# A change to a kernel

A Trainium2 kernel in raw Bass. Each change is traced through the code before it is run; then its result is given, and at the end why.

## The inputs

From the reference program:

~~~python
D_MODEL = 1024
BATCH = 1
SEQ = 256
DEPTH = 2
DEC_BATCH = 8
DEC_SEQ = 1
PAST_LEN = 1024
PAGE_SIZE = 128
N_HEADS = 8
N_KV_HEADS = 2
GROUP = N_HEADS // N_KV_HEADS
HEAD_DIM = 64
WINDOW = 128
ATTN_BLOCK = 128
ROPE_THETA = 10000.0
DN_HEADS = 4
DN_DK = 128
DN_DV = 128
CONV_W = 4
DN_CHUNK = 64
D_FF = 2816
EPS = 1e-6
ATTN_Q = N_HEADS * HEAD_DIM
ATTN_KV = N_KV_HEADS * HEAD_DIM
DN_QK = DN_HEADS * DN_DK
DN_V = DN_HEADS * DN_DV
CONV_DIM = 2 * DN_QK + DN_V
SPLIT_SIZES = (ATTN_Q, ATTN_KV, ATTN_KV, CONV_DIM, DN_V, DN_HEADS, DN_HEADS, D_MODEL, D_MODEL)
IN_COLS = sum(SPLIT_SIZES)
kernel_name = "hybrid_swa_sink_gated_deltanet_macaron_step"
_drawn_inputs = setup_inputs
def setup_inputs(seed: int = 0) -> dict:
    key = jax.random.key(seed)
    ks = jax.random.split(key, 24)
    nrm = jax.random.normal
    f32 = jnp.float32
    dt = jnp.exp(jax.random.uniform(ks[14], (DEPTH, DN_HEADS), minval=math.log(1e-3), maxval=math.log(1e-1)))
    return {
        "x_prompt": nrm(ks[0], (BATCH, SEQ, D_MODEL), f32),
        "x_sample": nrm(ks[1], (DEC_BATCH, DEC_SEQ, D_MODEL), f32),
        "cache_swa_k": nrm(ks[2], (DEPTH, DEC_BATCH, WINDOW, N_KV_HEADS, HEAD_DIM), f32),
        "cache_swa_v": nrm(ks[3], (DEPTH, DEC_BATCH, WINDOW, N_KV_HEADS, HEAD_DIM), f32),
        "state_dn": 0.05 * nrm(ks[4], (DEPTH, DEC_BATCH, DN_HEADS, DN_DK, DN_DV), f32),
        "state_conv": nrm(ks[5], (DEPTH, DEC_BATCH, CONV_W - 1, CONV_DIM), f32),
        "ffn1_norm": 1.0 + 0.02 * nrm(ks[6], (DEPTH, D_MODEL), f32),
        "ffn1_w_gate_up": nrm(ks[7], (DEPTH, D_MODEL, 2 * D_FF), f32) * D_MODEL ** -0.5,
        "ffn1_w_down": nrm(ks[8], (DEPTH, D_FF, D_MODEL), f32) * D_FF ** -0.5,
        "mix_norm": 1.0 + 0.02 * nrm(ks[9], (DEPTH, D_MODEL), f32),
        "w_in": nrm(ks[10], (DEPTH, D_MODEL, IN_COLS), f32) * D_MODEL ** -0.5,
        "q_norm": 1.0 + 0.02 * nrm(ks[11], (DEPTH, HEAD_DIM), f32),
        "k_norm": 1.0 + 0.02 * nrm(ks[12], (DEPTH, HEAD_DIM), f32),
        "attn_sinks": 0.5 * nrm(ks[13], (DEPTH, N_HEADS), f32),
        "conv_w": nrm(ks[15], (DEPTH, CONV_W, CONV_DIM), f32) * CONV_W ** -0.5,
        "dn_A_log": jnp.log(jax.random.uniform(ks[16], (DEPTH, DN_HEADS), minval=1.0, maxval=16.0)),
        "dn_dt_bias": dt + jnp.log(-jnp.expm1(-dt)),
        "dn_out_norm": 1.0 + 0.02 * nrm(ks[17], (DEPTH, DN_DV), f32),
        "w_attn_o": nrm(ks[18], (DEPTH, ATTN_Q, D_MODEL), f32) * ATTN_Q ** -0.5,
        "w_dn_o": nrm(ks[19], (DEPTH, DN_V, D_MODEL), f32) * DN_V ** -0.5,
        "w_out": nrm(ks[20], (DEPTH, D_MODEL, D_MODEL), f32) * D_MODEL ** -0.5,
        "ffn2_norm": 1.0 + 0.02 * nrm(ks[21], (DEPTH, D_MODEL), f32),
        "ffn2_w_gate_up": nrm(ks[22], (DEPTH, D_MODEL, 2 * D_FF), f32) * D_MODEL ** -0.5,
        "ffn2_w_down": nrm(ks[23], (DEPTH, D_FF, D_MODEL), f32) * D_FF ** -0.5,
    }
def setup_inputs(seed=0):
    import zlib
    import numpy as np
    out = dict(_drawn_inputs(seed))
    spreads = {}
    factors = {'ffn1_norm': 3.927,
     'q_norm': 31.858,
     'k_norm': 8.68,
     'attn_sinks': 56.016,
     'dn_out_norm': 28.328,
     'ffn2_norm': 5.007}
    for name, (base, spread) in spreads.items():
        noise = np.random.default_rng([zlib.crc32(name.encode()), seed]).standard_normal(out[name].shape)
        drawn = base * np.exp(spread * noise) if base else spread * noise
        out[name] = __import__('jax').numpy.asarray(drawn.astype(out[name].dtype))
    for name, factor in factors.items():
        out[name] = (out[name] * factor).astype(out[name].dtype)
    return out
~~~

## The kernel

This version passes the check below. Parts that the changes do not touch are left out, as marked.

~~~python
from contextlib import ExitStack
import numpy as np
import concourse.bass as bass
from concourse import mybir
F32 = mybir.dt.float32
F32R = mybir.dt.float32r
ACT = mybir.ActivationFunctionType
ALU = mybir.AluOpType
AX = mybir.AxisListType
P = 128
DEPTH, D_MODEL, D_FF = 2, 1024, 2816
T, B = 256, 8
N = T + B
PAST_LEN, WINDOW = 1024, 128
N_HEADS, N_KV, HEAD_DIM = 8, 2, 64
GROUP = N_HEADS // N_KV
H, DK, CONV_W = 4, 128, 4
EPS = 1e-6
# ... lines 19 to 52 left out
C_DT = C_ALOG + 4
NPAR = C_DT + 4
K_ID, K_ONES, K_LE, K_GT, K_PERM, K_BLK2 = 0, 128, 256, 384, 512, 640
# ... lines 56 to 62 left out
NCON = K_MROW + 32
class Signal:
    def __init__(self, sem, per_layer, before=0):
        self.sem, self.per_layer, self.before = sem, per_layer, before
    def at(self, layer, n):
        return layer * self.per_layer + (self.before + n)
class Steps:
    def __init__(self, sem, name, plan):
        self.sem, self.n = sem, 0
        self.seen = plan.setdefault(name, {})
    def mark(self, *name):
# ... lines 74 to 79 stand in the diff
    c = np.zeros((P, NCON), np.float32)
    i = np.arange(P)
    c[:, K_ID:K_ID + P] = np.eye(P)
    c[:, K_ONES:K_ONES + P] = 1
    c[:, K_LE:K_LE + P] = i[:, None] <= i[None]
    c[:, K_GT:K_GT + P] = i[:, None] > i[None]
    half = HEAD_DIM // 2
    for m in range(P):
        k = m + half if m % HEAD_DIM < half else m - half
        c[k, K_PERM + m] = -1.0 if m % HEAD_DIM < half else 1.0
        c[m, K_BLK2 + m // HEAD_DIM] = 1
    pos = np.concatenate([np.arange(T), np.full(B, PAST_LEN)]).astype(np.float32)
# ... lines 92 to 96 left out
    for lv in range(1, 7):
        s = 2 ** lv
        j = np.array([b * 2 * s + e for b in range(P // (2 * s)) for e in range(s)])
        c[:, K_LEV + 64 * (lv - 1):K_LEV + 64 * lv] = (i[:, None] // (2 * s) == j[None] // (2 * s)) & (i[:, None] % (2 * s) >= s)
# ... lines 101 to 167 left out
def build(nc, stream, xT, params, consts, outs, ins, plan):
    ctx = ExitStack()
    with ctx:
# ... lines 171 to 183 left out
        con = place("con", NCON)
        par_all = place("par_all", DEPTH * NPAR)
        par = place("par", NPAR)
# ... lines 187 to 197 left out
        banks = [ctx.enter_context(nc.psum_tensor(f"bank{i}", [P, 512], F32)) for i in range(8)]
# ... lines 199 to 203 left out
        def sig(name, per_layer, before=0):
# ... lines 205 to 214 left out
        par_ready = sig("par_ready", 1)
# ... lines 216 to 464 left out
        M = [{n: place("m0" + n, 512) for n in names},
             {n: place("m1" + n, 512, at=craw_at + 512 * i) for i, n in enumerate(names)}]
# ... lines 467 to 487 left out
        qvar, rqa = place("qvar", 16), place("rqa", 16)
        svar, srst = place("svar", 1), place("srst", 1)
# ... lines 490 to 492 left out
        prod, qsq = place("prod", 64), place("qsq", 64)
# ... lines 494 to 500 left out
        pe_ba, pe_dn, pe_at, pe_sd = steps("pe_ba"), steps("pe_dn"), steps("pe_at"), steps("pe_sd")
        v_ba, v_conv, v_dn, v_at, v_sd = steps("v_ba"), steps("v_conv"), steps("v_dn"), steps("v_at"), steps("v_sd")
        a_ba, a_conv, a_dn, a_at, a_sd = steps("a_ba"), steps("a_conv"), steps("a_dn"), steps("a_at"), steps("a_sd")
        g_mix = steps("g_mix")
        v_gate, a_gate = steps("v_gate"), steps("a_gate")
        pe_ad, v_ad, a_ad = steps("pe_ad"), steps("v_ad"), steps("a_ad")
# ... lines 507 to 513 left out
        TE, VE, SE, GE = nc.tensor, nc.vector, nc.scalar, nc.gpsimd
        one_col = con[:, K_ONES:K_ONES + 1]
# ... lines 516 to 523 left out
        def hd4(t):
            return t.rearrange("p (h d) -> p h d", h=4)
        def hs(t, h):
            return t[:, h * P:(h + 1) * P]
# ... lines 528 to 544 left out
        def tok(c):
            return slice(c * P, (c + 1) * P)
        BA_, B7 = banks[6], banks[7]
        CB = [(banks[2], banks[3]), (banks[4], banks[5])]
# ... lines 549 to 681 left out
                    GE.tensor_tensor(pa, pa, pb, ALU.add).then_inc(g_mix.sem, g_mix.mark("add", tap))
                    GE.wait_ge(g_mix.sem, g_mix.at(L, "add", tap))
# ... lines 684 to 702 left out
                SE.wait_ge(pe_dn.sem, pe_dn.at(L, "stats", "k"))
# ... lines 704 to 714 left out
        def pe_stats(L, grp, n):
            o, c, h = {"k": 400, "q": 440}[grp], n // 4, n % 4
            s3 = sq4.rearrange("p (h t) -> p h t", h=4)
# ... lines 718 to 724 left out
                          stop=True).then_inc(pe_dn.sem, pe_dn.mark("stats", grp))
        def dve_stats(L, grp):
            o = {"k": 0, "q": 40}[grp]
            VE.wait_ge(pe_dn.sem, pe_dn.at(L, "stats", grp))
# ... lines 729 to 806 left out
        def dve_A(L, c):
            VE.wait_ge(pe_dn.sem, pe_dn.at(L, "kk", c))
            VE.wait_ge(v_dn.sem, v_dn.at(L, "E", c))
            for h in range(H):
                VE.scalar_tensor_tensor(out=hs(M[c]["Y"], h), in0=hs(CB[c][0], h), scalar=bet[:, 4 * c + h:4 * c + h + 1],
                                        in1=hs(M[c]["P"], h), op0=ALU.mult, op1=ALU.mult).then_inc(v_dn.sem, v_dn.mark("A", c, h))
        def pe_B(L, c):
            pe_turn(L, c, lambda h: hs(M[c]["Y"], h), CB[c][1], "B", (v_dn, ("A", c, 3)))
        def act_B(L, c):
            SE.wait_ge(pe_dn.sem, pe_dn.at(L, "B", c))
            SE.copy(M[c]["B"][:, :], CB[c][1][:, :]).then_inc(a_dn.sem, a_dn.mark("B", c))
        def dve_U0(L, c):
            VE.wait_ge(a_dn.sem, a_dn.at(L, "B", c))
            VE.tensor_tensor(hd4(M[c]["U"][:, :]), hd4(M[c]["B"][:, :]), bcm(con[:, K_M0:K_M0 + P], 4),
                             ALU.mult).then_inc(v_dn.sem, v_dn.mark("U00", c))
            VE.wait_ge(v_dn.sem, v_dn.at(L, "U00", c))
            VE.tensor_tensor(hd4(M[c]["U"][:, :]), bcm(ident, 4), hd4(M[c]["U"][:, :]),
                             ALU.subtract).then_inc(v_dn.sem, v_dn.mark("U0", c))
        def pe_T0(L, c):
            TE.wait_ge(a_dn.sem, a_dn.at(L, "B", c))
            pe_turn(L, c, lambda h: hs(M[c]["U"], h), CB[c][1], "T0", (v_dn, ("U0", c)))
        def act_T0(L, c):
            SE.wait_ge(pe_dn.sem, pe_dn.at(L, "T0", c))
            SE.copy(M[c]["T"][:, :], CB[c][1][:, :]).then_inc(a_dn.sem, a_dn.mark("T0", c))
        def even(t, h, s):
            return hs(t, h).rearrange("p (n two e) -> p n two e", two=2, e=s)[:, :, 0]
        def pe_Y(L, c, lv):
            if lv == 1:
                TE.wait_ge(a_dn.sem, a_dn.at(L, "T0", c))
            else:
                TE.wait_ge(a_dn.sem, a_dn.at(L, "U", c, lv - 1))
            for h in range(H):
                mm = TE.matmul(CB[c][0][:, 64 * h:64 * h + 64], hs(M[c]["B"], h), even(M[c]["T"], h, 2 ** lv),
                               start=True, stop=True)
            mm.then_inc(pe_dn.sem, pe_dn.mark("Y", c, lv))
        def dve_Y(L, c, lv):
            VE.wait_ge(pe_dn.sem, pe_dn.at(L, "Y", c, lv))
            VE.tensor_tensor(hd4(M[c]["Y"][:, 0:256]), hd4(CB[c][0][:, 0:256]),
                             bcm(con[:, K_LEV + 64 * (lv - 1):K_LEV + 64 * lv], 4),
                             ALU.mult).then_inc(v_dn.sem, v_dn.mark("Y", c, lv))
        def pe_Z(L, c, lv):
            TE.wait_ge(v_dn.sem, v_dn.at(L, "Y", c, lv))
# ... lines 849 to 859 stand in the diff
                             ALU.subtract).then_inc(v_dn.sem, v_dn.mark("T", c, lv))
        def pe_U(L, c, lv):
            pe_turn(L, c, lambda h: hs(M[c]["T"], h), CB[c][0], f"U{lv}", (v_dn, ("T", c, lv)))
        def act_U(L, c, lv):
            SE.wait_ge(pe_dn.sem, pe_dn.at(L, f"U{lv}", c))
            SE.copy(M[c]["U"][:, :], CB[c][0][:, :]).then_inc(a_dn.sem, a_dn.mark("U", c, lv))
        QKB = BA_
        def pe_qk_product(L, c):
            TE.wait_ge(v_conv.sem, v_conv.at(L, "silu", 1))
            TE.wait_ge(a_dn.sem, a_dn.at(L, "kT", c))
            if c:
                TE.wait_ge(a_dn.sem, a_dn.at(L, "PT", 0))
            else:
                TE.wait_ge(a_at.sem, a_at.at(L, "vtok"))
            for h in range(H):
                mm = TE.matmul(hs(QKB, h), cvt("q", h)[:, tok(c)], hs(kTd(c), h), start=True, stop=True)
            mm.then_inc(pe_dn.sem, pe_dn.mark("qk", c))
        def dve_qk(L, c):
            VE.wait_ge(pe_dn.sem, pe_dn.at(L, "qk", c))
            VE.wait_ge(v_dn.sem, v_dn.at(L, "rq"))
            for h in range(H):
                VE.scalar_tensor_tensor(out=hs(M[c]["P"], h), in0=hs(QKB, h), scalar=rkq[:, 40 + 4 * c + h:41 + 4 * c + h],
                                        in1=hs(M[c]["P"], h), op0=ALU.mult, op1=ALU.mult).then_inc(v_dn.sem, v_dn.mark("P", c, h))
        def pe_PT(L, c):
            pe_turn(L, c, lambda h: hs(M[c]["P"], h), QKB, "PT", (v_dn, ("P", c, 3)))
        def act_PT(L, c):
            SE.wait_ge(pe_dn.sem, pe_dn.at(L, "PT", c))
            SE.copy(M[c]["P"][:, :], QKB[:, :]).then_inc(a_dn.sem, a_dn.mark("PT", c))
        def pe_v_turn(L, c):
            TE.wait_ge(v_dn.sem, v_dn.at(L, "T", c, 6))
            pe_turn(L, c, lambda h: cvt("v", h)[:, tok(c)], CB[c][1], "v tok", (v_conv, ("silu", 2)))
        def dve_bV(L, c):
            VE.wait_ge(pe_dn.sem, pe_dn.at(L, "v tok", c))
# ... lines 893 to 907 stand in the diff
            for h in range(H):
                mm = TE.matmul(hs(CB[1][1], h), hs(M[1]["T"], h), hs(M[1]["U"], h), start=True, stop=True)
            mm.then_inc(pe_dn.sem, pe_dn.mark("wT"))
        def act_u0(L):
            SE.wait_ge(pe_dn.sem, pe_dn.at(L, "u0"))
            SE.copy(M[0]["K"][:, :], CB[0][0][:, :]).then_inc(a_dn.sem, a_dn.mark("u0"))
            SE.wait_ge(pe_dn.sem, pe_dn.at(L, "wT"))
            SE.activation(M[0]["T"][:, :], CB[1][1][:, :], ACT.Copy, scale=-1.0).then_inc(a_dn.sem, a_dn.mark("wT"))
        def pe_S1(L):
            TE.wait_ge(a_dn.sem, a_dn.at(L, "u0"))
            for h in range(H):
                mm = TE.matmul(hs(CB[0][0], h), hs(M[0]["Y"], h), hs(M[0]["K"], h), start=True, stop=True)
            mm.then_inc(pe_dn.sem, pe_dn.mark("S1"))
            for h in range(H):
                mm = TE.matmul(hs(CB[0][1], h), hs(M[0]["P"], h), hs(M[0]["K"], h), start=True, stop=True)
            mm.then_inc(pe_dn.sem, pe_dn.mark("o0"))
        def act_S1(L):
            SE.wait_ge(pe_dn.sem, pe_dn.at(L, "S1"))
            SE.copy(M[0]["U"][:, :], CB[0][0][:, :]).then_inc(a_dn.sem, a_dn.mark("S1"))
        def dve_o0(L):
            VE.wait_ge(pe_dn.sem, pe_dn.at(L, "o0"))
            VE.tensor_copy(M[0]["B"][:, :], CB[0][1][:, :]).then_inc(v_dn.sem, v_dn.mark("o", 0))
        def pe_u1(L):
            TE.wait_ge(a_dn.sem, a_dn.at(L, "S1"))
            for h in range(H):
                TE.matmul(hs(CB[1][0], h), hs(M[1]["U"], h), hs(M[1]["B"], h), start=True, stop=False)
                mm = TE.matmul(hs(CB[1][0], h), hs(M[0]["T"], h), hs(M[0]["U"], h), start=False, stop=True)
            mm.then_inc(pe_dn.sem, pe_dn.mark("u1"))
            for h in range(H):
                mm = TE.matmul(hs(CB[1][1], h), cvt("q", h)[:, tok(1)], hs(M[0]["U"], h), start=True, stop=True)
            mm.then_inc(pe_dn.sem, pe_dn.mark("qS"))
        def act_u1(L):
            SE.wait_ge(pe_dn.sem, pe_dn.at(L, "u1"))
            SE.copy(M[1]["K"][:, :], CB[1][0][:, :]).then_inc(a_dn.sem, a_dn.mark("u1"))
# ... lines 942 to 945 left out
        def pe_o1(L):
            TE.wait_ge(a_dn.sem, a_dn.at(L, "u1"))
# ... lines 948 to 1060 left out
        def dve_k_back(L):
            VE.wait_ge(pe_at.sem, pe_at.at(L, "kT"))
            VE.tensor_copy(kT[:, :], B7[:, 0:N]).then_inc(v_at.sem, v_at.mark("kT"))
        def pe_v_turn_att(L):
            TE.wait_ge(win_free.sem, win_free.at(L, at_tile(13)))
            TE.wait_ge(v_at.sem, v_at.at(L, "ktok"))
            for b, (c0, c1, _, p1) in enumerate(BLK):
                mm = turn(BA_[0:p1, b * P:(b + 1) * P], av[:, c0:c1])
            mm.then_inc(pe_at.sem, pe_at.mark("v tok"))
        def act_v_tok(L):
            SE.wait_ge(pe_at.sem, pe_at.at(L, "v tok"))
            SE.copy(vtok[:, 0:2 * P], BA_[:, 0:2 * P]).then_inc(a_at.sem, a_at.mark("vtok0"))
            SE.copy(vtok[0:B, 2 * P:3 * P], BA_[0:B, 2 * P:3 * P]).then_inc(a_at.sem, a_at.mark("vtok"))
        def act_q_sq(L, t):
            SE.wait_ge(win_free.sem, win_free.at(L, at_tile(14 + t)))
            if t == 0:
                SE.wait_ge(pe_dn.sem, pe_dn.at(L, "stats", "q"))
            SE.activation(sq4[:, t * N:(t + 1) * N], tile_of(aq, t), ACT.Square).then_inc(a_at.sem, a_at.mark("q sq", t))
        def pe_q_rope(L, t):
# ... lines 1080 to 1084 left out
            TE.matmul(B7[:, 0:N], con[:, K_PERM:K_PERM + P], tile_of(aq, t), start=True,
                      stop=True).then_inc(pe_at.sem, pe_at.mark("q rot", t))
        def dve_q_rope(L, t):
            VE.wait_ge(pe_at.sem, pe_at.at(L, "q rot", t))
            VE.wait_ge(v_at.sem, v_at.at(L, "rope", "k" if t == 0 else t - 1))
            VE.wait_ge(a_at.sem, a_at.at(L, "q sq", t))
            dve_rope(L, tile_of(aq, t), tile_of(aq, t), C_QW, C_QWR, t)
        def fence(L, mm, name):
            mm.then_inc(pe_at.sem, pe_at.mark(name))
            TE.wait_ge(pe_at.sem, pe_at.at(L, name))
        def dve_q_sq(L):
            VE.wait_ge(a_at.sem, a_at.at(L, "q sq", 3))
            for kv in range(2):
                half = slice(64 * kv, 64 * kv + 64)
                VE.tensor_copy(qsq[half, 32 * kv:32 * kv + 32].rearrange("p (t b) -> p t b", t=4),
                               sq4.rearrange("p (h t) -> p h t", h=4)[half, :, T:N]).then_inc(v_at.sem, v_at.mark("q sq", kv))
        def pe_q_stats(L, n):
# ... lines 1102 to 1118 stand in the diff
                VE.tensor_copy(qsq[half, 32 * kv:32 * kv + 32].rearrange("p (t b) -> p t b", t=4),
                               aq[:, :].rearrange("p (t n) -> p t n", t=4)[half, :, T:N]).then_inc(v_at.sem, v_at.mark("q both", kv))
            for kv in range(2):
                half = slice(64 * kv, 64 * kv + 64)
                VE.tensor_tensor(prod[half, 32 * kv:32 * kv + 32].rearrange("p (t b) -> p t b", t=4),
                                 aq[:, :].rearrange("p (t n) -> p t n", t=4)[half, :, T:N], bcm(kT[half, T:N], 4),
                                 ALU.mult).then_inc(v_at.sem, v_at.mark("prod", kv))
            VE.wait_ge(g_mix.sem, g_mix.at(L, "q rsqrt"))
            VE.tensor_scalar(rqa[:, :], rqa[:, :], HEAD_DIM ** -0.5, None, ALU.mult).then_inc(v_at.sem, v_at.mark("rqa"))
        def pool_q(L):
            GE.wait_ge(v_at.sem, v_at.at(L, "svar"))
            GE.tensor_tensor(rqa[:, :], qvar[:, :], mhalf[:, 0:16], ALU.pow).then_inc(g_mix.sem, g_mix.mark("q rsqrt"))
# ... lines 1131 to 1136 stand in the diff
            if b == B - 1:
                TE.wait_ge(v_at.sem, v_at.at(L, "prod", 1))
                TE.matmul(BA_[0:64, 64:65], prod[:, :], one_col, start=True, stop=True).then_inc(pe_at.sem, pe_at.mark("s scores"))
        def dve_s_scores(L):
            VE.wait_ge(pe_at.sem, pe_at.at(L, "s scores"))
            VE.tensor_copy(sT[:, :], BA_[:, 0:64]).then_inc(v_at.sem, v_at.mark("sT"))
            VE.wait_ge(g_mix.sem, g_mix.at(L, "s rsqrt"))
            VE.tensor_scalar(sl[0:64, P:P + 1], BA_[0:64, 64:65], srst[0:64, :], HEAD_DIM ** -0.5, ALU.mult,
                             ALU.mult).then_inc(v_at.sem, v_at.mark("s new"))
        def pe_s_turn(L):
            TE.wait_ge(v_at.sem, v_at.at(L, "s new"))
            turn(BA_[0:64, P:2 * P], sT[:, :]).then_inc(pe_at.sem, pe_at.mark("s turn"))
        def dve_s_soft(L):
            VE.wait_ge(pe_at.sem, pe_at.at(L, "s turn"))
            VE.tensor_scalar(sl[0:64, 0:P], BA_[0:64, P:2 * P], srst[0:64, :], HEAD_DIM ** -0.5, ALU.mult,
# ... lines 1152 to 1155 left out
            VE.tensor_scalar(snm[0:64, :], smax[0:64, :], par[0:64, C_SINKROW:C_SINKROW + 1], -1.0, ALU.max,
                             ALU.mult).then_inc(v_at.sem, v_at.mark("snm"))
        def act_s_soft(L):
            SE.wait_ge(v_at.sem, v_at.at(L, "snm"))
            SE.activation(sl[0:64, 0:P + 1], sl[0:64, 0:P + 1], ACT.Exp, bias=snm[0:64, :],
                          accum_out=sden[0:64, :]).then_inc(a_at.sem, a_at.mark("s exp"))
            SE.activation(sesk[0:64, :], par[0:64, C_SINKROW:C_SINKROW + 1], ACT.Exp,
                          bias=snm[0:64, :]).then_inc(a_at.sem, a_at.mark("s sink"))
        def dve_s_probs(L):
            VE.wait_ge(a_at.sem, a_at.at(L, "s sink"))
            VE.tensor_tensor(sden[0:64, :], sden[0:64, :], sesk[0:64, :], ALU.add).then_inc(v_at.sem, v_at.mark("sden"))
# ... lines 1167 to 1311 left out
        def dve_delta(L, r):
# ... lines 1313 to 1322 left out
            VE.scalar_tensor_tensor(out=d.rearrange("p (h b) -> p h b", h=2), in0=v2, scalar=0.5,
                                    in1=d.rearrange("p (h b) -> p h b", h=2), op0=ALU.mult,
                                    op1=ALU.subtract).then_inc(v_sd.sem, v_sd.mark("v-", r))
            VE.wait_ge(v_sd.sem, v_sd.at(L, "v-", r))
            VE.tensor_tensor(d, d, bt_, ALU.mult).then_inc(v_sd.sem, v_sd.mark("delta", r))
            VE.wait_ge(v_sd.sem, v_sd.at(L, "delta", r))
            VE.tensor_tensor(col16(osq, r), col16(qkb, r), d, ALU.mult).then_inc(v_sd.sem, v_sd.mark("qk d", r))
            VE.wait_ge(v_sd.sem, v_sd.at(L, "qk d", r))
            VE.tensor_tensor(t, t, col16(osq, r), ALU.add).then_inc(v_sd.sem, v_sd.mark("o", r))
            if r:
                VE.wait_ge(v_sd.sem, v_sd.at(L, "o", 1))
                VE.tensor_tensor(osq[:, :], tmp32[:, :], tmp32[:, :], ALU.mult).then_inc(v_sd.sem, v_sd.mark("o sq"))
        def pe_rows(L, r):
            TE.wait_ge(v_sd.sem, v_sd.at(L, "delta", r))
            if r:
                TE.wait_ge(a_sd.sem, a_sd.at(L, "rows", 0))
            for j in range(2):
                s = 8 * (2 * r + j)
                turn(hs(banks[2][0:B, :], j), dlt[:, s:s + B])
                mm = turn(hs(banks[2][0:B, :], 2 + j), kq2[:, s:s + B])
            mm.then_inc(pe_sd.sem, pe_sd.mark("rows", r))
        def act_rows(L, r):
            SE.wait_ge(pe_sd.sem, pe_sd.at(L, "rows", r))
            if r:
                SE.wait_ge(d_kv.sem, d_kv.at(L, 64))
            SE.copy((rows0, rows1)[r][0:B, :], banks[2][0:B, :]).then_inc(a_sd.sem, a_sd.mark("rows", r))
        def drow(h):
            return (smx, otok)[h % 2][0:B, 0:B * P]
        def dve_drow(L, h):
            VE.wait_ge(a_sd.sem, a_sd.at(L, "rows", 0))
            VE.wait_ge(pe_at.sem, pe_at.at(L, "oT", 1) if h else pe_at.at(L, "pv", 7))
            d = rows0[0:B, P * h:P * h + P]
            VE.tensor_tensor(drow(h).rearrange("p (b e) -> p b e", b=B), bcm(d, B), bc(con[0:B, K_ID:K_ID + B], P),
                             ALU.mult).then_inc(v_sd.sem, v_sd.mark("drow", h))
        def act_drow(L, h):
            if h == 2:
                SE.wait_ge(a_sd.sem, a_sd.at(L, "rows", 1))
            SE.wait_ge(pe_sd.sem, pe_sd.at(L, "outer", h - 2))
            for b in range(B):
# ... lines 1362 to 1378 stand in the diff
            if h == 3:
                TE.wait_ge(v_sd.sem, v_sd.at(L, "S", 1, 7))
            krow = (rows0, rows1)[r][0:B, P * (2 + j):P * (3 + j)]
            for n in range(2):
                mm = TE.matmul(outer_banks(h)[n][:, :], krow, drow(h)[:, 512 * n:512 * n + 512], start=True, stop=True)
            mm.then_inc(pe_sd.sem, pe_sd.mark("outer", h))
        def dve_state(L, h):
            VE.wait_ge(pe_sd.sem, pe_sd.at(L, "outer", h))
            for b in range(B):
                s = 8 * h + b
                VE.scalar_tensor_tensor(out=state(h, b), in0=state(h, b), scalar=abc[:, s:s + 1],
                                        in1=hs(outer_banks(h)[b // 4], b % 4), op0=ALU.mult,
                                        op1=ALU.add).then_inc(v_sd.sem, v_sd.mark("S", h, b))
        def act_state_out(L, h):
            SE.wait_ge(v_sd.sem, v_sd.at(L, "S", h, 7))
# ... lines 1394 to 1396 left out
        def pe_onorm(L):
            TE.wait_ge(v_sd.sem, v_sd.at(L, "o sq"))
            TE.matmul(banks[3][0:32, 128:129], osq[:, :], one_col, start=True, stop=True).then_inc(pe_sd.sem, pe_sd.mark("oss"))
        def dve_onorm_sample(L):
            VE.wait_ge(pe_sd.sem, pe_sd.at(L, "oss"))
            VE.tensor_scalar(osv[0:32, 0:1], banks[3][0:32, 128:129], 1.0 / DK, EPS, ALU.mult, ALU.add).then_inc(v_sd.sem, v_sd.mark("osv"))
        def pool_onorm_sample(L):
            GE.wait_ge(v_sd.sem, v_sd.at(L, "osv"))
            GE.tensor_tensor(osr[0:32, 0:1], osv[0:32, 0:1], mhalf[0:32, 0:1], ALU.pow).then_inc(g_mix.sem, g_mix.mark("osr"))
        def dve_o_diag(L):
            VE.wait_ge(g_mix.sem, g_mix.at(L, "osr"))
            VE.tensor_scalar(dgs[0:32, 0:32], con[0:32, K_ID:K_ID + 32], osr[0:32, 0:1], None,
                             ALU.mult).then_inc(v_sd.sem, v_sd.mark("o diag"))
        def pe_o_spread(L):
            TE.wait_ge(v_at.sem, v_at.at(L, "oal", 1))
            TE.wait_ge(v_sd.sem, v_sd.at(L, "o diag"))
            TE.matmul(banks[7][:, 0:32], con[0:32, K_ONES:K_ONES + P], dgs[0:32, 0:32], start=True,
                      stop=True).then_inc(pe_sd.sem, pe_sd.mark("o spread"))
        def dve_od_sample(L):
            VE.wait_ge(pe_sd.sem, pe_sd.at(L, "o spread"))
            VE.tensor_tensor(tmp32[:, :], tmp32[:, :], banks[7][:, 0:32], ALU.mult).then_inc(v_sd.sem, v_sd.mark("on"))
            VE.wait_ge(v_sd.sem, v_sd.at(L, "on"))
# ... lines 1419 to 1421 left out
        def pe_branches(L, m, branch):
# ... lines 1423 to 1437 left out
            else:
                mm.then_inc(pe_ad.sem, pe_ad.mark(branch, m))
        def dve_branches(L, m):
            ga, gd = tile_of(gt, 2 * m), tile_of(gt, 2 * m + 1)
            VE.wait_ge(a_gate.sem, a_gate.at(L, "gate", m))
            VE.wait_ge(pe_ad.sem, pe_ad.at(L, "a", m))
            VE.scalar_tensor_tensor(out=ga, in0=ga, scalar=1.0, in1=banks[m % 2][:, 0:N], op0=ALU.add,
                                    op1=ALU.mult).then_inc(v_ad.sem, v_ad.mark("a", m))
            if m % 2:
                VE.wait_ge(w_used.sem, w_used.at(L, U_AD + m // 2 + 1))
            else:
                VE.wait_ge(pe_ad.sem, pe_ad.at(L, "d", m))
            VE.scalar_tensor_tensor(out=gd, in0=gd, scalar=1.0, in1=banks[6 + m % 2][:, 0:N], op0=ALU.add,
                                    op1=ALU.mult).then_inc(v_ad.sem, v_ad.mark("d", m))
            VE.wait_ge(v_ad.sem, v_ad.at(L, "d", m))
            VE.tensor_tensor(ga, ga, gd, ALU.add).then_inc(v_ad.sem, v_ad.mark("mix", m))
        def act_branches(L, m):
            SE.wait_ge(v_ad.sem, v_ad.at(L, "mix", m))
            SE.copy(tile_of(mixh, m), tile_of(gt, 2 * m)).then_inc(a_ad.sem, a_ad.mark("mixh", m))
        def dve_mix_tail(L, m):
            VE.wait_ge(a_ad.sem, a_ad.at(L, "mixh", m))
            VE.tensor_tensor(mixl(m), tile_of(gt, 2 * m), tile_of(mixh, m).bitcast(F32),
                             ALU.subtract).then_inc(v_ad.sem, v_ad.mark("mixl", m))
        def pe_out(L, m):
# ... lines 1462 to 1464 left out
            if m < 2:
                TE.wait_ge(v_ad.sem, v_ad.at(L, "d", 7) if m else v_ad.at(L, "a", 6))
            else:
                TE.wait_ge(x_done.sem, x_done.at(L, 8 + m - 1))
            for k in range(KT):
                if m == 0:
                    TE.wait_ge(v_ad.sem, v_ad.at(L, "mixl", k))
# ... lines 1472 to 1478 stand in the diff
            if s == 13:
                pe_decay(L, 0)
            if s == 17:
                pe_k_turn(L, 0)
            if s == 19:
                pe_decays(L)
            if s == 20:
                pe_kT(L, 0)
# ... lines 1487 to 1493 stand in the diff
            if s == 28:
# ... lines 1495 to 1500 stand in the diff
                pe_qk_product(L, 0)
            if s == 31:
                pe_kT(L, 1)
            if s == 32:
                pe_kk(L, 1)
# ... lines 1506 to 1518 stand in the diff
                pe_sample_spread(L)
            if s == 47:
                pe_s_turn(L)
# ... lines 1522 to 1544 left out
                pe_o1(L)
            if s == 66:
                pe_rows(L, 0)
            if s == 65:
# ... lines 1549 to 1559 stand in the diff
                pe_k_rope(L)
            if s == 25:
                pe_k_turn_att(L)
            if s == 34:
# ... lines 1564 to 1575 stand in the diff
                    (dve_Y, dve_Z)[(s - s0) % 3](L, c, (s - s0) // 3 + 1)
        def dve_slot(L, s):
            if s == 5:
                dve_ba(L)
# ... lines 1580 to 1608 left out
                dve_kn(L, 1)
            if s == 32:
                dve_A(L, 1)
                dve_q_rope(L, 0)
# ... lines 1613 to 1619 stand in the diff
            if s == 41:
                dve_q_stats(L)
            if s == 46:
# ... lines 1623 to 1674 left out
                dve_od(L)
            if s == 31:
                dve_stats(L, "q")
            if s == 23:
# ... lines 1679 to 1690 stand in the diff
            if s == 7:
                act_ba_ln(L)
            if s == 9:
                act_ba_sample(L)
# ... lines 1695 to 1701 left out
            if s == 20:
                act_kT(L, 0)
            if s in (11, 25, 41):
                act_stage(L, (11, 25, 41).index(s))
# ... lines 1706 to 1712 stand in the diff
            if s == 28:
# ... lines 1714 to 1731 stand in the diff
            if s == 47:
                act_s_soft(L)
            for p in range(4):
                if s == 52 + 5 * p:
# ... lines 1736 to 1756 left out
                act_states_in(L, 1)
            if s == 66:
                act_s2_out(L)
                act_rows(L, 0)
# ... lines 1761 to 1767 stand in the diff
                act_od(L)
            if s == 42:
                act_conv(L, 2)
            if s == 22:
                act_k_sq(L)
# ... lines 1773 to 1784 stand in the diff
            if s == 17:
                pool_stats(L, "k")
            if s == 32:
                pool_stats_sample(L, "k")
# ... lines 1789 to 1803 left out
        def act_stage(L, g):
            SE.copy(stp[:, 12 * g:12 * g + 12].rearrange("p (c t) -> p c t", c=4), craw4(g)[:, :, T:T + 3])
            SE.copy(sts[:, 32 * g:32 * g + 32].rearrange("p (c b) -> p c b", c=4),
                    craw4(g)[:, :, T + 3:CW]).then_inc(a_conv.sem, a_conv.mark("stage", g))
        def act_conv_out(L):
            SE.wait_ge(a_conv.sem, a_conv.at(L, "stage", 2))
            SE.dma_start(outs["convp"][L, :, :], stp[:, :]).then_inc(d_conv.sem, 16)
            SE.dma_start(outs["convs"][L, :, 24 * B:36 * B], sts[:, :]).then_inc(d_conv.sem, 16)
        def act_kv_out(L):
            SE.wait_ge(v_at.sem, v_at.at(L, "ktok"))
            SE.wait_ge(a_at.sem, a_at.at(L, "vtok"))
            for name, t in (("k", ktok), ("v", vtok)):
                SE.dma_start(outs[name + "p"][L, :, :], t[:, P:2 * P]).then_inc(d_kv.sem, 16)
                SE.dma_start(outs[name + "s"][L, :, WINDOW - 1, :], t[0:B, 2 * P:3 * P]).then_inc(d_kv.sem, 16)
        def act_states_in(L, r):
            if r == 0:
                SE.wait_ge(pe_at.sem, pe_at.at(L, "s pv"))
# ... lines 1821 to 1938 left out
        def _(sp):
# ... lines 1940 to 1946 left out
            sp.dma_start(par_all[:, :], params).then_inc(par_in, 16)
# ... lines 1948 to 1950 left out
            sp.dma_start(con[:, 0:K_LE], consts[:, 0:K_LE]).then_inc(ones_in, 16)
            load(1, 1, None)
            sp.dma_start(con[:, K_LE:NCON], consts[:, K_LE:NCON]).then_inc(consts_in, 16)
            load(2, 2, None)
            with sp.Fori(1, STREAM // RING) as i:
# ... lines 1956 to 1966 left out
        def _(pool):
# ... lines 1968 to 1975 left out
            for name in ("k", "v"):
                for l in range(DEPTH):
                    pool.dma_start(outs[name + "s"][l, :, 0:WINDOW - 1, :], ins[name + "cache"][l, :, 1:WINDOW, :]
# ... lines 1979 to 1985 stand in the diff
        @block.scalar
        def _(act):
            act.wait_ge(w_loaded[0], 16)
            nc.scalar.copy(slot(whi, 0), slot(raw, 0)).then_inc(w_head.sem, 1)
            act.wait_ge(par_in, 16)
            for m in range(KT):
                if m % (KT // 2) == 0:
                    act.wait_ge(x_in[m // (KT // 2)], 16)
                nc.scalar.activation(tile_of(xh, m), tile_of(x, m), ACT.Copy,
# ... lines 1995 to 2001 stand in the diff
                act_down(L, 0)
                act_mix(L)
                act_out_done(L)
                act_gate_up(L, 1)
                act_down(L, 1)
# ... lines 2007 to 2013 stand in the diff
                pe_gate_up(L, 1)
                pe_down(L, 1)
        @block.vector
        def _(dve):
# ... lines 2018 to 2022 left out
            nc.vector.memset(qsq[:, :], 0.0).then_inc(ready0, 1)
# ... lines 2024 to 2033 left out
            for m in range(KT):
# ... lines 2035 to 2037 left out
                nc.vector.scalar_tensor_tensor(out=tile_of(xl, m), in0=tile_of(x, m), scalar=par_all[:, C_N1 + m:C_N1 + m + 1],
                                               in1=tile_of(xh, m).bitcast(F32), op0=ALU.mult,
                                               op1=ALU.subtract).then_inc(xl_done.sem, 1)
                if m:
                    dve.wait_ge(acc_done.sem, m)
                dve.wait_ge(sq_done.sem, m + 1)
# ... lines 2044 to 2053 stand in the diff
                dve_mix(L)
                dve_gate_up(L, 1)
                dve_down(L, 1)
def kernel(**inputs):
# ... lines 2058 to 2063 left out
    arrays = {
        "stream": host_stream(a),
        "xT": tokens.T.reshape(KT, P, N).transpose(1, 0, 2).reshape(P, KT * N).copy(),
# ... lines 2067 to 2099 left out
~~~

## The check

Each version is built for the chip and then run in the instruction-level simulator with its race detector on. The run must end, and the outputs must be finite and agree with the reference within bounds. A version can fail by a data race, a semaphore race, a deadlock, NaN or inf, wrong values, a read of memory that it has not written, or a refusal by the build. The simulator fills memory that was never written with NaN and refuses most reads of bytes that still belong to an earlier tile. The race detector takes semaphore waits and drains, with what follows from them, as order. Queue order serves between TensorE's matmuls and transposes, except in the row-tile case below; on another engine it does not order a compute instruction's write after an earlier compute instruction's read, whatever the distance. It also counts as data races, when nothing orders them, two engines on one PSUM bank and 32-partition quadrant, reads included; two matmuls from different row tiles of one tiling mode into one bank and quadrant; and two Pool instructions in which different Q7 cores both read or both write the same 16 partitions, the cores being counted from each operand's start partition. A wait on an engine's compute instruction covers its earlier compute instructions. Most reads of SBUF or PSUM bytes last written under another tensor's name are refused, padding included.

## Change 1, to the kernel above

~~~diff
--- before.py
+++ after.py
@@ -74,6 +74,8 @@
         self.n += 1
         self.seen[name] = self.n
         return 1
+    def layer(self):
+        self.n = 0
     def at(self, layer, *name):
         return layer * max(self.seen.values(), default=1) + self.seen.get(name, 1)
 def host_constants():
@@ -849,11 +851,19 @@
             if lv > 1:
                 TE.wait_ge(a_dn.sem, a_dn.at(L, "U", c, lv - 1))
             for h in range(H):
-                mm = TE.matmul(CB[c][1][:, 64 * h:64 * h + 64], hs(M[c]["U"], h), M[c]["Y"][:, 64 * h:64 * h + 64],
-                               start=True, stop=True)
+                if lv == 6:
+                    mm = TE.matmul(CB[c][1][0:64, 64 * h:64 * h + 64], M[c]["Y"][:, 64 * h:64 * h + 64],
+                                   hs(M[c]["U"], h)[:, 64:128], start=True, stop=True)
+                else:
+                    mm = TE.matmul(CB[c][1][:, 64 * h:64 * h + 64], hs(M[c]["U"], h), M[c]["Y"][:, 64 * h:64 * h + 64],
+                                   start=True, stop=True)
             mm.then_inc(pe_dn.sem, pe_dn.mark("Z", c, lv))
         def dve_Z(L, c, lv):
             VE.wait_ge(pe_dn.sem, pe_dn.at(L, "Z", c, lv))
+            if lv == 6:
+                t = hd4(M[c]["U"][0:64, :])[:, :, 64:128]
+                VE.tensor_tensor(t, t, hd4(CB[c][1][0:64, 0:256]), ALU.subtract).then_inc(v_dn.sem, v_dn.mark("T", c, lv))
+                return
             s = 2 ** lv
             t = M[c]["T"][:, :].rearrange("p (n two e) -> p n two e", two=2, e=s)[:, :, 0]
             VE.tensor_tensor(t, t, CB[c][1][:, 0:256].rearrange("p (n e) -> p n e", e=s),
@@ -893,15 +903,15 @@
             VE.tensor_tensor(hd4(M[c]["B"][:, :]), hd4(CB[c][1][:, :]), bc(hbs[:, 4 * c:4 * c + 4], P),
                              ALU.mult).then_inc(v_dn.sem, v_dn.mark("bV", c))
             if c:
-                VE.wait_ge(pe_dn.sem, pe_dn.at(L, "U6", c))
+                VE.wait_ge(pe_dn.sem, pe_dn.at(L, "Z", c, 6))
                 VE.tensor_tensor(hd4(M[c]["T"][:, :]), hd4(M[c]["K"][:, :]), bc(kbs[:, 4 * c:4 * c + 4], P),
                                  ALU.mult).then_inc(v_dn.sem, v_dn.mark("Kb"))
             VE.tensor_tensor(hd4(M[c]["Y"][:, :]), hd4(M[c]["K"][:, :]), bc(eg[:, 8 + 4 * c:12 + 4 * c], P),
                              ALU.mult).then_inc(v_dn.sem, v_dn.mark("Kdec", c))
         def pe_u0(L):
             TE.wait_ge(v_dn.sem, v_dn.at(L, "Kdec", 1))
-            TE.wait_ge(a_dn.sem, a_dn.at(L, "U", 0, 6))
-            TE.wait_ge(a_dn.sem, a_dn.at(L, "U", 1, 6))
+            TE.wait_ge(v_dn.sem, v_dn.at(L, "T", 0, 6))
+            TE.wait_ge(v_dn.sem, v_dn.at(L, "T", 1, 6))
             for h in range(H):
                 mm = TE.matmul(hs(CB[0][0], h), hs(M[0]["U"], h), hs(M[0]["B"], h), start=True, stop=True)
             mm.then_inc(pe_dn.sem, pe_dn.mark("u0"))
@@ -1102,17 +1112,16 @@
             t, b = n % 4, n // 4
             if n == 0:
                 TE.wait_ge(a_at.sem, a_at.at(L, "q sq", 3))
-                TE.wait_ge(a_dn.sem, a_dn.at(L, "PT", 1))
             s3 = sq4.rearrange("p (h t) -> p h t", h=4)
-            TE.matmul(BA_[:, 400 + 8 * b + 2 * t:402 + 8 * b + 2 * t], s3[:, t, tok(b)], con[:, K_BLK2:K_BLK2 + 2],
+            TE.matmul(B7[:, 400 + 8 * b + 2 * t:402 + 8 * b + 2 * t], s3[:, t, tok(b)], con[:, K_BLK2:K_BLK2 + 2],
                       start=True, stop=True)
             if n == 7:
                 TE.wait_ge(v_at.sem, v_at.at(L, "q sq", 1))
-                TE.matmul(BA_[0:64, 65:66], qsq[:, :], one_col, start=True, stop=True).then_inc(pe_at.sem, pe_at.mark("q stats"))
+                TE.matmul(B7[0:64, 416:417], qsq[:, :], one_col, start=True, stop=True).then_inc(pe_at.sem, pe_at.mark("q stats"))
         def dve_q_stats(L):
             VE.wait_ge(pe_at.sem, pe_at.at(L, "q stats"))
-            VE.tensor_scalar(qvar[:, :], BA_[:, 400:416], 1.0 / HEAD_DIM, EPS, ALU.mult, ALU.add).then_inc(v_at.sem, v_at.mark("qvar"))
-            VE.tensor_scalar(svar[0:64, :], BA_[0:64, 65:66], 1.0 / HEAD_DIM, EPS, ALU.mult, ALU.add).then_inc(v_at.sem, v_at.mark("svar"))
+            VE.tensor_scalar(qvar[:, :], B7[:, 400:416], 1.0 / HEAD_DIM, EPS, ALU.mult, ALU.add).then_inc(v_at.sem, v_at.mark("qvar"))
+            VE.tensor_scalar(svar[0:64, :], B7[0:64, 416:417], 1.0 / HEAD_DIM, EPS, ALU.mult, ALU.add).then_inc(v_at.sem, v_at.mark("svar"))
             VE.wait_ge(v_at.sem, v_at.at(L, "rope", 3))
             for kv in range(2):
                 half = slice(64 * kv, 64 * kv + 64)
@@ -1131,6 +1140,7 @@
             GE.tensor_tensor(srst[0:64, :], svar[0:64, :], mhalf[0:64, 0:1], ALU.pow).then_inc(g_mix.sem, g_mix.mark("s rsqrt"))
         def pe_s_scores(L, b):
             if b == 0:
+                TE.wait_ge(a_dn.sem, a_dn.at(L, "PT", 1))
                 TE.wait_ge(d_kc.sem, d_kc.at(L, 16))
                 TE.wait_ge(v_at.sem, v_at.at(L, "q both", 1))
             mm = TE.matmul(BA_[:, b:b + 57:8], kc[:, b * P:(b + 1) * P], qsq[:, b:b + 57:8], start=True, stop=True)
@@ -1362,17 +1372,17 @@
                 SE.activation(drow(h)[:, b * P:(b + 1) * P], rows1[0:B, P * (h - 2):P * (h - 1)], ACT.Copy,
                               scale=con[0:B, K_ID + b:K_ID + b + 1]).then_inc(a_sd.sem, a_sd.mark("drow", h, b))
         def outer_banks(h):
-            return ((banks[2], banks[3]), (banks[4], banks[5]))[h % 2]
+            return ((banks[4], banks[5]), (banks[2], banks[3]))[h % 2]
         def pe_outer(L, h):
             r, j = h // 2, h % 2
             if r:
                 TE.wait_ge(a_sd.sem, a_sd.at(L, "drow", h, B - 1))
             else:
                 TE.wait_ge(v_sd.sem, v_sd.at(L, "drow", h))
-            if h == 0:
+            if h == 1:
                 TE.wait_ge(v_sd.sem, v_sd.at(L, "osv"))
                 TE.wait_ge(a_sd.sem, a_sd.at(L, "rows", 1))
-            if h == 1:
+            if h == 0:
                 TE.wait_ge(v_dn.sem, v_dn.at(L, "od", 1))
             if h == 2:
                 TE.wait_ge(v_sd.sem, v_sd.at(L, "S", 0, 7))
@@ -1472,7 +1482,7 @@
                 mm = product(banks[7 if m % 2 else 0][:, 0:N], u % RING, t0 + k, tile_of(mixh, k), mixl(k),
                              k == 0, k == KT - 1)
             mm.then_inc(w_used.sem if m % 2 else out_ready.sem, 1)
-        LEV0, LEV1 = 28, 37
+        LEV0, LEV1 = 29, 37
         def pe_slot(L, s):
             if s == 4:
                 pe_ba_turn(L)
@@ -1487,7 +1497,7 @@
             if s == 22:
                 pe_kk(L, 0)
             for c, s0 in ((0, LEV0), (1, LEV1)):
-                if s0 <= s < s0 + 18:
+                if s0 <= s < s0 + 17:
                     (pe_Y, pe_Z, pe_U)[(s - s0) % 3](L, c, (s - s0) // 3 + 1)
             if s == 24:
                 pe_B(L, 0)
@@ -1495,6 +1505,7 @@
                 pe_decay(L, 1)
                 pe_k_back(L)
                 pe_v_turn_att(L)
+                pe_T0(L, 0)
             if s == 29:
                 pe_k_turn(L, 1)
             if s == 30:
@@ -1506,13 +1517,9 @@
                 pe_q_rope(L, 0)
             if s == 33:
                 pe_B(L, 1)
-            if s == 35:
+            if s == 36:
+                pe_T0(L, 1)
                 pe_PT(L, 0)
-            if s == 36:
-                pe_qk_product(L, 1)
-                pe_T0(L, 1)
-            if s == 38:
-                pe_PT(L, 1)
             if s == 40:
                 pe_q_rope(L, 3)
             if s == 47:
@@ -1549,11 +1556,11 @@
                 pe_oT(L, 0)
                 pe_oT(L, 1)
             if s == 72:
-                pe_rows(L, 1)
                 pe_onorm(L)
             if s == 74:
                 pe_outer(L, 0)
                 pe_o_spread(L)
+                pe_rows(L, 1)
             if s == 75:
                 pe_outer(L, 1)
             if s == 23:
@@ -1564,12 +1571,13 @@
                 pe_q_rope(L, 1)
             if s == 37:
                 pe_q_rope(L, 2)
+                pe_qk_product(L, 1)
             if s == 48:
                 pe_v_turn(L, 0)
-            if s == 27:
-                pe_T0(L, 0)
             if s == 73:
                 pe_o_turn(L)
+            if s == 39:
+                pe_PT(L, 1)
         def dve_levels(L, s):
             for c, s0 in ((0, LEV0), (1, LEV1)):
                 if s0 <= s < s0 + 18 and (s - s0) % 3 < 2:
@@ -1613,7 +1621,6 @@
             if s == 33:
                 dve_U0(L, 1)
                 dve_q_factor(L)
-                dve_qk(L, 0)
             if s == 40:
                 dve_q_rope(L, 3)
                 dve_q_sq(L)
@@ -1679,12 +1686,12 @@
                 dve_k_rope(L)
             if s == 26:
                 dve_k_norm(L)
-            if s == 37:
-                dve_qk(L, 1)
             if s == 34:
                 dve_q_rope(L, 1)
+                dve_qk(L, 0)
             if s == 38:
                 dve_q_rope(L, 2)
+                dve_qk(L, 1)
         def act_slot(L, s):
             if s == 5:
                 act_ba(L)
@@ -1706,7 +1713,7 @@
             if s == 24:
                 act_B(L, 0)
             for c, s0 in ((0, LEV0), (1, LEV1)):
-                if s0 <= s < s0 + 18 and (s - s0) % 3 == 2:
+                if s0 <= s < s0 + 17 and (s - s0) % 3 == 2:
                     act_U(L, c, (s - s0) // 3 + 1)
             if s == 26:
                 act_conv(L, 1)
@@ -1714,18 +1721,17 @@
                 act_decay(L, 1)
                 act_conv_sq(L, 1)
                 act_v_tok(L)
+                act_T0(L, 0)
             if s == 31:
                 act_kT(L, 1)
                 act_q_sq(L, 0)
             if s == 33:
                 act_B(L, 1)
                 act_q_sq(L, 1)
-            if s == 35:
-                act_PT(L, 0)
             if s == 37:
-                act_kv_out(L)
+                act_q_sq(L, 3)
             if s == 39:
-                act_q_sq(L, 3)
+                act_PT(L, 1)
             if s == 44:
                 act_z(L)
                 act_conv_out(L)
@@ -1761,7 +1767,6 @@
             if s >= 49 and s % 4 == 1 and (s - 49) // 4 < 7:
                 act_gate(L, (s - 49) // 4)
             if s == 73:
-                act_rows(L, 1)
                 act_oa(L)
             if s == 75:
                 act_gate(L, 7)
@@ -1773,12 +1778,13 @@
             if s == 36:
                 act_q_sq(L, 2)
                 act_T0(L, 1)
-            if s == 38:
-                act_PT(L, 1)
-            if s == 27:
-                act_T0(L, 0)
+                act_PT(L, 0)
             if s == 71:
                 act_sink(L)
+            if s == 41:
+                act_kv_out(L)
+            if s == 74:
+                act_rows(L, 1)
         def pool_slot(L, s):
             if s in (9, 25, 40):
                 pool_conv(L, (9, 25, 40).index(s))
@@ -1979,7 +1985,8 @@
                                    ).then_inc(d_shift, 16)
             for l in range(DEPTH):
                 pool.dma_start(outs["convs"][l, :, 0:24 * B], ins["cst"][l, :, 12 * B:36 * B]).then_inc(d_shift, 16)
-            with pool.Fori(0, DEPTH) as L:
+            for L in range(DEPTH):
+                g_mix.layer()
                 pool_factor(L, 0)
                 pool_mix(L)
                 pool_factor(L, 2)
@@ -1995,7 +2002,9 @@
                                      scale=par_all[:, C_N1 + m:C_N1 + m + 1]).then_inc(xh_done.sem, 1)
             act.wait_ge(w_loaded[1], 16)
             nc.scalar.copy(slot(whi, 1), slot(raw, 1)).then_inc(w_head.sem, 1)
-            with act.Fori(0, DEPTH) as L:
+            for L in range(DEPTH):
+                for s in (a_ba, a_conv, a_dn, a_at, a_sd, a_gate, a_ad):
+                    s.layer()
                 act_loads(L)
                 act.wait_ge(par_ready.sem, par_ready.at(L, 1))
                 act_gate_up(L, 0)
@@ -2007,7 +2016,9 @@
         @block.tensor
         def _(pe):
             nc.tensor.sem_inc(w_used.sem, 1)
-            with pe.Fori(0, DEPTH) as L:
+            for L in range(DEPTH):
+                for s in (pe_ba, pe_dn, pe_at, pe_sd, pe_ad):
+                    s.layer()
                 pe_gate_up(L, 0)
                 pe_down(L, 0)
                 pe_mix(L)
@@ -2044,10 +2055,12 @@
                 nc.vector.tensor_tensor(acc[:, :], acc[:, :], tile_of(sq, m % 2), ALU.add).then_inc(acc_done.sem, 1)
             split_whole(0, 1, 1)
             dve.wait_ge(ones_in, 16)
-            with dve.Fori(0, DEPTH) as L:
+            for L in range(DEPTH):
+                for s in (v_ba, v_conv, v_dn, v_at, v_sd, v_gate, v_ad):
+                    s.layer()
                 dve.wait_ge(xh_done.sem, xh_done.at(L, 0))
                 dve.wait_ge(xl_done.sem, xl_done.at(L, 0))
-                nc.vector.tensor_copy(par[:, :], par_all[:, bass.ds(L * NPAR, NPAR)]).then_inc(par_ready.sem, 1)
+                nc.vector.tensor_copy(par[:, :], par_all[:, L * NPAR:(L + 1) * NPAR]).then_inc(par_ready.sem, 1)
                 dve.wait_ge(par_ready.sem, par_ready.at(L, 1))
                 dve_gate_up(L, 0)
                 dve_down(L, 0)
~~~

### Trace

1. The hunks, in order.
 - `Steps.layer()` resets `n`. Four `Fori(0, DEPTH)` loops become Python loops with resets, and the `par` copy uses a plain slice.
 - Level 6: `pe_Z` computes a 64-row product into `CB[c][1]`, `dve_Z` subtracts it in `U`, and U6 disappears (`< s0 + 17`).
 - `dve_bV` and `pe_u0` wait on Z6 and T6 instead of U6.
 - Query statistics move from `BA_` to `B7` columns 400:417. The `PT 1` wait moves to `pe_s_scores`.
 - `outer_banks` swaps, with its waits.
 - LEV0 goes from 28 to 29; T0(0), PT, qk, q_sq(3), kv_out and rows(1) change slots.

2. Does the reset give the right counts? `mark` returns 1 after `self.n += 1; self.seen[name] = self.n`. Layer 0 numbers a name k, and after `layer()` layer 1 numbers it k again. `at(1, name)` is `max(seen) + k`, the value the semaphore reaches in the second trip. The reset lists hold seven v_ names, seven a_ names, five pe_ names and `g_mix`, which are all the printed `steps(...)`. For layer 1 the slice is NPAR:2·NPAR, inside DEPTH·NPAR. This closes for the printed signals.

3. Is the level 6 algebra equal? A matmul is `lhsT.T @ rhs`. The old Z was U.T @ Y, and `T[:, 0:64]` lost it; U is T transposed, so U rows 0:64 lose Y.T @ U. The new product has lhsT Y (128x64) and rhs U columns 64:128, giving 64x64 on partitions 0:64. The omitted columns 0:64 need U rows 64:128 there, because the mask `i % 128 >= 64` zeroes Y rows 0:63. U is upper triangular, so that block is zero. The in-place output is `U[0:64]`, four heads, columns 64:128. Its shape, [64,4,64], matches `hd4(CB[c][1][0:64, 0:256])`. One input is PSUM and one SBUF, both starting at partition 0, which is legal. The values agree.

4. Who still needs T or U6? `M[0]["T"]` is rewritten in `act_u0`, behind the wait on PE "wT". `M[1]["T"]` is rewritten as Kb after PE Z6, and its last reader, the Y6 matmul, is earlier on PE. `M[c]["Y"]` becomes Kdec after DVE's own wait on Z6. `pe_u0` waits T(0,6) and T(1,6), which also cover the DVE Y6 read of bank `CB[0][0]`; `CB[1][1]` is covered by Kdec 1. Any left-out wait naming U6 cannot be judged.

5. Slot trips of the levels. For c=0, Y(0,1) is at 29, Z(0,6) at 29+16=45, and U(0,5) at 43. T0(0) runs at 28 on PE and ACT, after `pe_v_turn_att` and `act_v_tok` respectively, so Y(0,1)'s wait on T0 is served before it. For c=1, T0 is at 36, Y(1,1) at 37 and Z(1,6) at 53. A middle trip: Y(0,4) at 38 needs U(0,3), which ACT makes at 37 ahead of `act_q_sq(L, 3)`. No cycle appears.

6. The qk and PT moves. `dve_qk(0)` at 34 follows the factor at 33; PT(0) is at 36 on PE and ACT; qk(1) at 37 waits PT 0; `dve_qk(1)` is at 38; PT(1) at 39. `BA_` passes PE, DVE, PE, ACT, each with a wait. The score matmuls overwrite `BA_` only after the relocated `PT 1` wait. `act_q_sq(3)` at 37 waits for `at_tile(17)`, whose producer is left out.

7. Do the swapped outer banks hold? h=0 writes banks 4 and 5 after "od" 1. h=1 writes 2 and 3 after "osv", which read bank 3, and "rows" 1, which read bank 2. h=2 waits S(0,7) and h=3 waits S(1,7), the readers of their respective pairs. Rows(1) follows o_spread on PE, and ACT takes it at 74 before outer(1) at 75. `act_kv_out` at 41 precedes the `d_kv` wait in `act_rows(1)`. This closes on the printed lines.

8. Is bank 7 free when the query statistics start? `pe_q_rope(3)` at 40 writes `B7[:, 0:N]`, columns 0:264, and `dve_q_rope(3)` waits "q rot" 3; the k path evacuates the same columns of `B7` on DVE, so the DVE side of the rotation reads this bank. `pe_q_stats(0)` writes `B7` columns 400:402 on all 128 partitions. Column 400 and column 263 share one 2 KiB bank, and the Trainium skill's PSUM page says that two engines on one bank and quadrant collide even at disjoint columns.

9. What orders that pair? At n=0 the only wait left is `a_at ... "q sq", 3`, an ACT square of `aq` now at slot 37, which precedes rope 3 and says nothing of DVE's rope 3. The wait on DVE's "q sq" 1 does follow rope 3 in the DVE queue, but it stands at n=7 after that trip's first matmul. So the statistics for n=0 to 6, and the first of n=7, have no printed wait of their own on rope 3. Before the change they wrote bank 6, which rope does not touch.

10. Could another PE wait cover it? Z(1,2) at PE slot 41 waits Y(1,2), made by DVE in slot 40. If `dve_levels` runs after `dve_slot`, that covers rope 3; if before, it does not. Z(0,5) at 42 waits Y(0,5) of DVE slot 41 and would cover any later statistics. The call slots of `pe_q_stats` and that order are left out. `dve_q_stats` is at slot 41, so early statistics are plausible.

11. Later use of bank 7: svar is read on DVE before "q both" 1, on which the scores wait, so PE work after the scores is ordered behind the statistics' readers.

12. Weighing. Algebra, counts and outer banks close. The riskiest access is the statistics write to bank 7 beside rope 3's read, with no direct wait for seven trips. An incidental level wait, in left-out order, could save it. The forecast is a PSUM bank conflict, with considerable doubt.

Verdict before the run: it fails with a data race (chance of passing: 48 in 100).

### Result

The version failed with a data race.

~~~text
PsumBankConflict: PSUM bank conflict (core 0): DVE READ(bank7) and the earlier PE WRITE(bank7) both use PSUM bank 7, partitions 0-31, and nothing orders them: the earlier instruction is PE instruction #2299 and engine DVE is only synchronized with PE instructions through #2286.
Prior Instruction I-3142 :  PE Matmult out=[dt.float32@bank7_set+414:[[512, 128], [1, 2]]] in=[dt.float32@con_55_set+640:[[2354, 128], [1, 2]], dt.float32@gt_69_set+1976:[[4224, 128], [1, 128]]] start_tensor_calc=True stop_tensor_calc=True tile_size=(128, 128) tile_position=(0, 0) 
Current Instruction I-8630 : DVE TensorScalarPtr out=[dt.float32@gt_69_set+2640:[[4224, 128], [1, 264]]] in=[dt.float32@bank7_set:[[512, 128], [1, 264]], dt.float32@par_57_set+33:[[102, 128], [1, 1]], dt.float32@con_55_set+906:[[2354, 128], [1, 264]]] op0=AluOpType.mult reverse0=False op1=AluOpType.mult reverse1=False apply_transpose=False is_tensor_scalar_addr=False is_scalar_tensor_tensor=True is_tensor_tensor_scan=False negate_second_output=False  update:S[v_at]++1
~~~

## Trying a fix

Steps 8 and 9 found this: PE's bank7+414 write is the first matmul of n=7 (400+8+6), still ahead of the "q sq" 1 wait; DVE's 264-column bank7 read is likely rope 3. All eight writes need that wait; grouping them at n=7 adds no earlier block.

~~~diff
--- before.py
+++ after.py
@@ -1110,12 +1110,12 @@
                                sq4.rearrange("p (h t) -> p h t", h=4)[half, :, T:N]).then_inc(v_at.sem, v_at.mark("q sq", kv))
         def pe_q_stats(L, n):
-            t, b = n % 4, n // 4
-            if n == 0:
+            if n == 7:
                 TE.wait_ge(a_at.sem, a_at.at(L, "q sq", 3))
-            s3 = sq4.rearrange("p (h t) -> p h t", h=4)
-            TE.matmul(B7[:, 400 + 8 * b + 2 * t:402 + 8 * b + 2 * t], s3[:, t, tok(b)], con[:, K_BLK2:K_BLK2 + 2],
-                      start=True, stop=True)
-            if n == 7:
                 TE.wait_ge(v_at.sem, v_at.at(L, "q sq", 1))
+                s3 = sq4.rearrange("p (h t) -> p h t", h=4)
+                for i in range(8):
+                    t, b = i % 4, i // 4
+                    TE.matmul(B7[:, 400 + 8 * b + 2 * t:402 + 8 * b + 2 * t], s3[:, t, tok(b)], con[:, K_BLK2:K_BLK2 + 2],
+                              start=True, stop=True)
                 TE.matmul(B7[0:64, 416:417], qsq[:, :], one_col, start=True, stop=True).then_inc(pe_at.sem, pe_at.mark("q stats"))
         def dve_q_stats(L):
~~~

DVE issues "q sq" 1 after rope 3, so the wait now puts every statistics write after the bank 7 read. The same wait stood at n=7 before, so no new cycle arises, and no mark or count changes. The first seven products read sq4 later, which a left-out writer might not allow for. The moved PT, rows and outer-bank steps were not fully exercised and may hide a second fault. Chance of passing: 77 in 100.

The patched version passed the check.

The pass confirms that ordering all eight statistics products behind DVE's "q sq" 1 cures the conflict; the patched version was not run on a chip. "All eight writes need that wait" is too strong: "rope" 3 already follows the bank 7 read. The patch keeps the bank move but gives up the spread of n=0 to 6 over their own calls. It was tested only whole; a wait on "rope" 3 before the product of n=0, with the calls left spread, was not tried. That the read belongs to rope 3 is inferred, since the body of `dve_rope` and the call slots of `pe_q_stats` are left out.

## Why change 1 failed

The rule comes from the check: two engines on one PSUM bank and quadrant need an order, reads included, even at disjoint columns. Before the change the statistics went to `BA_`, bank 6, which the rotation does not use, behind the `PT` 1 wait.

The Trainium skill's PSUM page says that a TensorE write overlapping a VectorE read in one bank and quadrant raises `PSUM_COLLISION` and mostly corrupts the read. A chip would be harmed where the two overlap (not run).

The trace in hindsight. The forecast was right, and steps 8 and 9 decided it. Step 10 rested on the left-out call slots of `pe_q_stats` and the order of `dve_levels`; its doubt is settled, since the message shows no incidental level wait ordering the pair. Steps 2, 4 and 6 also met left-out lines. The patched version keeps the counter resets, the level 6 product, the moved PT slots and the swapped outer banks, so its pass supports the conclusions of steps 2 to 7.

To carry over. When a change moves a matmul's output to another PSUM bank, check that every write there is ordered against the other engines' reads and writes of that bank in the same quadrants, even at disjoint columns; a wait placed before the last matmul does not hold back the earlier ones.
